# Final stage rebuilt: the last head's output share is accumulated on transposed rows in PSUM, with per-row-tile normalisation and a split last tile

A Trainium2 kernel in raw Bass, reviewed for correctness before it was run.

## The reference

~~~python
import math
import jax, jax.numpy as jnp
from jax import lax
import numpy as np
D_MODEL = 1024
BATCH = 1
SEQ = 512
DEPTH = 2
N_MIXERS = 2
EXPAND = 2
D_INNER = EXPAND * D_MODEL
EPS = 1e-6
HG_DK = 128
HG_HEADS = D_INNER // HG_DK
HG_DV = D_INNER // HG_HEADS
HG_CHUNK = 32
ATT_HEAD_DIM = 128
ATT_HEADS = D_INNER // ATT_HEAD_DIM
DILATED_GROUPS = ((128, 1), (512, 4), (2048, 16))
N_GROUPS = len(DILATED_GROUPS)
ATT_BLOCK = 128
N_BUCKETS = 32
MAX_DISTANCE = 2048
N_A = (DEPTH + 1) // 2
N_B = DEPTH // 2
ATT_IN_COLS = (3 * N_GROUPS + 1) * D_INNER
HG_IN_COLS = 4 * D_INNER
kernel_name = "hgrn2_dilated_swa_interleaved_hybrid"
def rmsnorm(x, g):
    xf = x.astype(jnp.float32)
    y = xf * lax.rsqrt(jnp.mean(xf * xf, axis=-1, keepdims=True) + EPS)
    return (y * g.astype(jnp.float32)).astype(x.dtype)
def proj_cols(u, w, start, width):
    return u @ w[:, start:start + width]
def hgrn2_mixer(u, w_in, lb, norm_g, w_out):
    B, S, _ = u.shape
    W = D_INNER
    q = proj_cols(u, w_in, 0, W)
    f_pre = proj_cols(u, w_in, W, W)
    i_in = proj_cols(u, w_in, 2 * W, W)
    gate = proj_cols(u, w_in, 3 * W, W)
    f = lb + (1.0 - lb) * jax.nn.sigmoid(f_pre.astype(jnp.float32))
    log_f = jnp.log(f)
    k = 1.0 - f
    n_chunks = S // HG_CHUNK
    def chunks(t):
        t = t.astype(jnp.float32).reshape(B, n_chunks, HG_CHUNK, HG_HEADS, -1)
        return t.transpose(1, 0, 3, 2, 4)
    causal = jnp.tril(jnp.ones((HG_CHUNK, HG_CHUNK), dtype=bool))
    def step(state, xs):
        q_c, k_c, lf_c, v_c = xs
        b = jnp.cumsum(lf_c, axis=2)
        b_last = b[:, :, -1:, :]
        q_dec = q_c * jnp.exp(b)
        scores = jnp.einsum('bhcd,bhsd->bhcs', q_dec, k_c * jnp.exp(-b))
        scores = jnp.where(causal, scores, 0.0)
        o = (jnp.einsum('bhcs,bhse->bhce', scores, v_c)
             + jnp.einsum('bhcd,bhde->bhce', q_dec, state))
        state = (jnp.exp(b_last[:, :, 0, :])[..., None] * state
                 + jnp.einsum('bhcd,bhce->bhde', k_c * jnp.exp(b_last - b), v_c))
        return state, o
    s0 = jnp.zeros((B, HG_HEADS, HG_DK, HG_DV), jnp.float32)
    _, o = lax.scan(step, s0, (chunks(q), chunks(k), chunks(log_f), chunks(i_in)))
    o = o.transpose(1, 0, 3, 2, 4).reshape(B, S, HG_HEADS, HG_DV)
    o = o * lax.rsqrt(jnp.mean(o * o, axis=-1, keepdims=True) + EPS)
    o = o.reshape(B, S, D_INNER) * norm_g.astype(jnp.float32)
    y = o * jax.nn.silu(gate.astype(jnp.float32))
    return y.astype(u.dtype) @ w_out
def t5_bucket(dist):
    max_exact = N_BUCKETS // 2
    df = jnp.maximum(dist, 1).astype(jnp.float32)
    large = max_exact + (jnp.log(df / max_exact) / math.log(MAX_DISTANCE / max_exact)
                         * (N_BUCKETS - max_exact)).astype(jnp.int32)
    large = jnp.minimum(large, N_BUCKETS - 1)
    return jnp.where(dist < max_exact, dist, large)
def dilated_group(q, k, v, bias_table, window, dilation):
    B, S, H, E = q.shape
    d = dilation
    L = S // d
    n_blk = -(-L // ATT_BLOCK)
    Lp = n_blk * ATT_BLOCK
    sub_window = window // d
    def by_residue(t):
        t = t.reshape(B, L, d, H, E).transpose(0, 2, 1, 3, 4)
        return jnp.pad(t, ((0, 0), (0, 0), (0, Lp - L), (0, 0), (0, 0)))
    def banded(t):
        t = jnp.pad(t, ((0, 0), (0, 0), (ATT_BLOCK, 0), (0, 0), (0, 0)))
        t = t.reshape(B, d, n_blk + 1, ATT_BLOCK, H, E)
        return jnp.concatenate([t[:, :, :-1], t[:, :, 1:]], axis=3)
    qb = by_residue(q).reshape(B, d, n_blk, ATT_BLOCK, H, E)
    kb = banded(by_residue(k))
    vb = banded(by_residue(v))
    a = jnp.arange(ATT_BLOCK)[:, None]
    c = jnp.arange(2 * ATT_BLOCK)[None, :]
    rel = ATT_BLOCK + a - c
    band = (rel >= 0) & (rel <= sub_window)
    kpos = (jnp.arange(n_blk)[:, None, None] - 1) * ATT_BLOCK + c[None]
    mask = band[None] & (kpos >= 0)
    bucket = t5_bucket(jnp.maximum(rel, 0) * d)
    bias = bias_table[bucket].astype(jnp.float32).transpose(2, 0, 1)
    s = jnp.einsum('brnqhe,brnkhe->brnhqk', qb, kb,
                   preferred_element_type=jnp.float32) * (E ** -0.5) + bias
    s = jnp.where(mask[None, None, :, None], s, -1e30)
    m = jnp.max(s, axis=-1, keepdims=True)
    p = jnp.exp(s - m)
    den = jnp.sum(p, axis=-1)
    o = jnp.einsum('brnhqk,brnkhe->brnqhe', p, vb.astype(jnp.float32))
    o = o / den.transpose(0, 1, 2, 4, 3)[..., None]
    lse = (m[..., 0] + jnp.log(den)).transpose(0, 1, 2, 4, 3)
    o = o.reshape(B, d, Lp, H, E)[:, :, :L].transpose(0, 2, 1, 3, 4).reshape(B, S, H, E)
    lse = lse.reshape(B, d, Lp, H)[:, :, :L].transpose(0, 2, 1, 3).reshape(B, S, H)
    return o, lse
def dilated_attention_mixer(u, w_in, rel_bias, w_out):
    B, S, _ = u.shape
    W = D_INNER
    outs, lses = [], []
    for g, (window, dilation) in enumerate(DILATED_GROUPS):
        base = 3 * g * W
        q = proj_cols(u, w_in, base, W).reshape(B, S, ATT_HEADS, ATT_HEAD_DIM)
        k = proj_cols(u, w_in, base + W, W).reshape(B, S, ATT_HEADS, ATT_HEAD_DIM)
        v = proj_cols(u, w_in, base + 2 * W, W).reshape(B, S, ATT_HEADS, ATT_HEAD_DIM)
        table = rel_bias[:, g * ATT_HEADS:(g + 1) * ATT_HEADS]
        o, lse = dilated_group(q, k, v, table, window, dilation)
        outs.append(o)
        lses.append(lse)
    wts = jax.nn.softmax(jnp.stack(lses, axis=0), axis=0)
    o = jnp.einsum('gbsh,gbshe->bshe', wts, jnp.stack(outs, axis=0)).reshape(B, S, W)
    gate = proj_cols(u, w_in, 3 * N_GROUPS * W, W)
    y = o * jax.nn.silu(gate.astype(jnp.float32))
    return y.astype(u.dtype) @ w_out
def setup_inputs(seed: int = 0) -> dict:
    key = jax.random.key(seed)
    ks = jax.random.split(key, 10)
    f32 = jnp.float32
    x = jax.random.normal(ks[0], (BATCH, SEQ, D_MODEL), f32)
    ln_g = 1.0 + 0.02 * jax.random.normal(ks[1], (DEPTH, D_MODEL), f32)
    hg_w_in = jax.random.normal(ks[2], (N_A, D_MODEL, HG_IN_COLS), f32) * D_MODEL ** -0.5
    hg_lb_logits = 0.1 * jax.random.normal(ks[3], (DEPTH + 1, D_INNER), f32)
    hg_norm_g = 1.0 + 0.02 * jax.random.normal(ks[4], (N_A, D_INNER), f32)
    hg_w_out = jax.random.normal(ks[5], (N_A, D_INNER, D_MODEL), f32) * D_INNER ** -0.5
    att_w_in = jax.random.normal(ks[6], (N_B, D_MODEL, ATT_IN_COLS), f32) * D_MODEL ** -0.5
    att_w_out = jax.random.normal(ks[7], (N_B, D_INNER, D_MODEL), f32) * D_INNER ** -0.5
    rel_bias = 0.2 * jax.random.normal(ks[8], (N_BUCKETS, N_GROUPS * ATT_HEADS), f32)
    final_g = 1.0 + 0.02 * jax.random.normal(ks[9], (D_MODEL,), f32)
    return {"x": x, "ln_g": ln_g, "hg_w_in": hg_w_in, "hg_lb_logits": hg_lb_logits,
            "hg_norm_g": hg_norm_g, "hg_w_out": hg_w_out, "att_w_in": att_w_in,
            "att_w_out": att_w_out, "rel_bias": rel_bias, "final_g": final_g}
def reference(x, ln_g, hg_w_in, hg_lb_logits, hg_norm_g, hg_w_out, att_w_in, att_w_out,
              rel_bias, final_g):
    lower_bounds = jnp.cumsum(jax.nn.softmax(hg_lb_logits.astype(jnp.float32), axis=0), axis=0)
    h = x
    for i in range(DEPTH):
        u = rmsnorm(h, ln_g[i])
        j = i // N_MIXERS
        if i % N_MIXERS == 0:
            y = hgrn2_mixer(u, hg_w_in[j], lower_bounds[i], hg_norm_g[j], hg_w_out[j])
        else:
            y = dilated_attention_mixer(u, att_w_in[j], rel_bias, att_w_out[j])
        h = h + y.astype(h.dtype)
    return rmsnorm(h, final_g)
_drawn_inputs = setup_inputs
def setup_inputs(seed=0):
    import zlib
    import numpy as np
    out = dict(_drawn_inputs(seed))
    spreads = {}
    factors = {}
    for name, (base, spread) in spreads.items():
        noise = np.random.default_rng([zlib.crc32(name.encode()), seed]).standard_normal(out[name].shape)
        drawn = base * np.exp(spread * noise) if base else spread * noise
        out[name] = __import__('jax').numpy.asarray(drawn.astype(out[name].dtype))
    for name, factor in factors.items():
        out[name] = (out[name] * factor).astype(out[name].dtype)
    return out
~~~

## The kernel before

This version passed the check below.

Parts that the change does not touch are left out, as marked.

~~~python
import itertools
from contextlib import ExitStack
import numpy as np
import concourse.bass as bass
from concourse import mybir
F32 = mybir.dt.float32
F32R = mybir.dt.float32r
ALU = mybir.AluOpType
ACT = mybir.ActivationFunctionType
AX = mybir.AxisListType
ds = bass.ds
P = 128
S = 512
D = 1024
W = 2048
KT = D // P
H = W // P
HQ = 4
NQ = H // HQ
ST = S // P
CH = 32
NC = P // CH
GROUPS = 3
RES = 4
BUCKETS = 32
EPS = 1e-6
QSCALE = float(P) ** -0.5
MASKED = -1e30
LN_MAX = 2.0 ** 63
SLOTS = 4
TW = 1024
BANKS = 3
EXT = 384
# ... lines 34 to 66 left out
HG = Layer(0, 0, 0, 3, 1)
AT = Layer(HG.tiles, HG.events, 3 * NQ * HG.groups, 7, GROUPS)
HG_COLS = (1 * W, 0 * W, 3 * W)
AT_COLS = (0, W, 3 * W, 4 * W, 6 * W, 7 * W, 9 * W)
HG_VALUE = (2 * W,)
AT_VALUE = (2 * W, 5 * W, 8 * W)
IN_LOOP = (2, 0, 1)
F_, Q_, G_ = 0, 1, 2
Q0, K0, Q1, K1, Q2, K2, GA = range(7)
LINKS_HG = 4 * 5
LINKS_AT = 4 * 8
CLASSES = 4
MEM = P // CLASSES
PAIR = P + MEM
STEPS = P // (CLASSES * RES)
TILES = [(0, 0)] + [(b, c) for b in range(1, ST) for c in (b - 1, b)] + [(r, g) for g in (1, 2) for r in range(RES)]
NATURAL = 2 * ST - 1
TURNED = NATURAL + RES
BATCHES = [range(i, min(i + 4, TURNED)) for i in range(0, TURNED, 4)]
def program(nc, x, ln_g, hg_w_in, hg_lb, hg_norm, hg_w_out, at_w_in, at_w_out, rel_bias, final_g,
            consts, classes, relmask, out):
    ctx = ExitStack()
    with ctx:
        def sb(name, shape, dt=F32):
            return ctx.enter_context(nc.sbuf_tensor(name, shape, dt))
        def sem(name):
            return ctx.enter_context(nc.semaphore(name))
# ... lines 94 to 97 left out
        ext_dram = nc.dram_tensor("ext_rows", [GROUPS, H, EXT], F32, kind="Internal").ap()
        bias_dram = nc.dram_tensor("bias_tiles", [H, P, 4 * P], F32, kind="Internal").ap()
        nat_dram = nc.dram_tensor("natural_stats", [2, S], F32, kind="Internal").ap()
        res_dram = nc.dram_tensor("residue_stats", [2, S], F32, kind="Internal").ap()
# ... lines 102 to 163 left out
        proj = [ctx.enter_context(nc.psum_tensor(f"proj{i}", [P, S], F32)) for i in range(BANKS)]
        inner = [ctx.enter_context(nc.psum_tensor(f"inner{i}", [P, S], F32)) for i in range(5)]
# ... lines 166 to 171 left out
        bank_free = [sem(f"bank_free{i}") for i in range(BANKS)]
        def sems(names):
            return [sem(n) for n in names.split()]
        ones_ready, ones_r_ready, eps_ready, x_T, x_copied = sems("ones_ready ones_r_ready eps_ready x_T x_copied")
# ... lines 176 to 190 left out
        kend_ready = sem("kend_ready")
        kT_done, kT_ready, U_done, state_ready = sems("kT_done kT_ready U_done state_ready")
        squared, osq_hi_ready, osq_ready = sems("squared osq_hi_ready osq_ready")
        osum_done, orstd_step, orstd_ready = sems("osum_done orstd_step orstd_ready")
        O_done, y_made, y_hi_ready, y_ready = sems("O_done y_made y_hi_ready y_ready")
        nat_done, res_done, nat_logits = sems("nat_done res_done nat_logits")
        res_logits, nat_probs, res_probs, bias_used = sems("res_logits nat_probs res_probs bias_used")
        stat_a, stat_b, merge_in, merge_exp = sems("stat_a stat_b merge_in merge_exp")
        scaled, T_done, T_even, T_odd = sems("scaled T_done T_even T_odd")
        spread_out = sem("spread_out")
        blocks_turned, pT_moved = sems("blocks_turned pT_moved")
        r_moved = [sem(f"r_moved{s}") for s in range(ST)]
        v_moved = [sem(f"v_moved{s}") for s in range(ST)]
        v_turned = [sem(f"v_turned{i}") for i in range(2)]
        fin_T, fin_base, fin_sq, fin_step, fin_rstd, fin_ready = sems("fin_T fin_base fin_sq fin_step fin_rstd fin_ready")
        bias_loaded = [sem("bias_n_loaded"), sem("bias_r_loaded")]
        out_stored = [sem(f"out_stored{i}") for i in range(2 * ST)]
        def head(q, h):
            return q * HQ + h
        def quads(eng, body):
            with eng.Fori(0, NQ - 1) as q:
                body(q, False)
            body(NQ - 1, True)
        def wait_turn(eng, met, signal, value):
            eng.wait_ge(signal, value)
            eng.sem_inc(met, 1)
        def wait_emptied(eng, layer, q, e):
            _, bank, before = layer.event(q, e)
            eng.wait_ge(bank_free[bank], before + 1)
        def wait_tile_done(eng, layer, q, n, last):
            if q is None:
# ... lines 222 to 229 left out
                eng.wait_ge(value_tile_done, count)
            else:
                eng.wait_ge(proj_done, layer.event(q, e)[0] + 1)
        def value_bank(layer, q, e):
            first = 0 if q is None else layer.heads
            if layer is AT and q is None and e < ST:
                return inner[e]
            if layer is AT and q is None and e == 2 * ST - 1:
                return inner[ST]
            if layer is HG and q is None and e == ST - 1:
                return inner[0]
            if layer is AT and q is not None and e == first + 2 * ST - 1:
                return inner[0]
            return proj[layer.event(q, e)[1]]
        def final_bank(t, half):
            return inner[t] if half == 0 else inner[ST] if t == 0 else proj[t - 1]
        FIRST_HALVES = ST * KT // 2
        def second_half(t):
            return FIRST_HALVES + (t + 1) * KT // 2
        block = ctx.enter_context(nc.Block())
        @block.sync
        def _(sp):
            def tile_source(layer, q, kind, group, part, in_loop):
                if kind == "head":
                    cols = (HG_COLS if layer is HG else AT_COLS)[part]
                    return w_in[layer][:, :, ds(head(q, group) * P + cols, P)], KT
                if kind == "value":
                    col = HG_VALUE[0] if layer is HG else AT_VALUE[IN_LOOP[group] if in_loop else group]
                    return w_in[layer][:, 2 * part:2 * part + 2, ds(q * (HQ * P) + col, HQ * P)], 2
                return w_out[layer][:, ds(q * HQ, HQ), part * 2 * P:(part + 1) * 2 * P], HQ
            def load(slot, source, k):
                sp.dma_start(raw[:, slot, :].rearrange("p (k n) -> p k n", k=k), source).then_inc(loaded[slot], 16)
            def load_after(layer, q, n, last):
                number, slot, _ = layer.tile(q, n)
# ... lines 264 to 274 left out
                else:
                    return
                wait_turn(sp, sp_met, w_ready, number + 1)
                load(slot, *tile_source(layer, 0 if where[0] is None else where[0], *where[1:], where[0] is not None))
            def load_x(t):
                sp.dma_start(nat[t].rearrange("p a b -> p (a b)"), x_v[t]).then_inc(x_loaded[t], 16)
            load_x(0)
            sp.dma_start(ident[:, :], consts[:, 0:P]).then_inc(const_loaded[0], 16)
            sp.dma_start(prow[0:16, P:2 * P], ln_g.rearrange("r (h p) -> (r h) p", p=P)).then_inc(const_loaded[3], 16)
            for t in range(1, ST):
                load_x(t)
            for n in range(1, SLOTS):
                load(n, *tile_source(HG, 0, "value", 0, n, False))
            sp.dma_start(prow[0:48, 0:P], hg_lb.rearrange("r (h p) -> (r h) p", p=P)).then_inc(const_loaded[1], 16)
            sp.dma_start(prow[48:64, 0:P], hg_norm.rearrange("r (h p) -> (r h) p", p=P)).then_inc(const_loaded[2], 16)
            sp.dma_start(causal[:, :, :].rearrange("p a b -> p (a b)"), consts[:, P:3 * P]).then_inc(const_loaded[4], 16)
            sp.dma_start(restart[:, :], consts[:, 3 * P:3 * P + S]).then_inc(const_loaded[4], 16)
            sp.dma_start(ext_sb, relmask).then_inc(const_loaded[6], 16)
            sp.dma_start(same_class[:, :], classes).then_inc(const_loaded[7], 16)
            with nc.allow_non_contiguous_dma("bias table with the heads on partitions"):
                sp.dma_start(relb_sb, rel_bias.rearrange("b (g h) -> h (b g)", g=GROUPS)).then_inc(const_loaded[5], 16)
            for layer in (HG, AT):
                for n in range(layer.pro):
                    load_after(layer, None, n, False)
                def body(q, last):
                    for n in range(layer.quad_tiles(last)):
                        load_after(layer, q, n, last)
                quads(sp, body)
            sp.wait_ge(O_done, 2 * H)
            sp.dma_start(fg_bc, final_g.rearrange("(a d) -> a d", a=1).broadcast_to([P, D])).then_inc(const_loaded[0], 16)
            for i in range(2 * ST):
                sp.wait_ge(fin_ready, i + 1)
                sp.dma_start(out_v[i // 2, :, (i % 2) * S:(i % 2 + 1) * S], nat[i // 2][:, i % 2, :])\
                    .then_inc(out_stored[i], 16)
            for s in out_stored:
                sp.wait_ge(s, 16)
            sp.wait_ge(ext_stored, 16)
        @block.gpsimd
        def _(pool):
            nc.gpsimd.memset(ones[:, :], 1.0).then_inc(ones_ready, 1)
            def load_bias(g):
                pool.dma_start(bias_n[:, :], bias_dram[ds(g, 1), :, 0:2 * P].rearrange("a p n -> p (a n)"))\
                    .then_inc(bias_loaded[0], 16)
                pool.dma_start(bias_r[:, :], bias_dram[ds(g, 1), :, 2 * P:2 * P + PAIR].rearrange("a p n -> p (a n)"))\
                    .then_inc(bias_loaded[1], 16)
            pool.wait_ge(const_loaded[5], 16)
            pool.wait_ge(const_loaded[6], 16)
# ... lines 322 to 396 left out
        def _(pe):
# ... lines 398 to 403 left out
            def head_tile(layer, q, n, half, first=False):
                number, slot, _ = layer.tile(q, n)
                _, bank, before = layer.event(q, n)
                if half == 0:
                    pe.wait_ge(w_ready, number + 1)
                    pe.wait_ge(bank_free[bank], before)
                for k in range(half * KT // 2, (half + 1) * KT // 2):
# ... lines 411 to 416 left out
            def values(layer, q, group, s, half):
# ... lines 418 to 422 left out
                for i in range(2 * half, 2 * half + 2):
                    number, slot, _ = layer.tile(q, first + i)
                    if s == 0:
                        pe.wait_ge(w_ready, number + 1)
                    for k in (2 * i, 2 * i + 1):
                        if q is None and s == 0:
# ... lines 429 to 436 left out
            def value_step(layer, group, k, s):
                number, slot, _ = layer.tile(None, 4 * group + k // 2)
                e = 4 * group + s
                _, bank, before = layer.event(None, e)
                if layer is HG and s == 0:
                    pe.wait_ge(w_ready if k % 2 else half_w_ready, k // 2 + 1)
                elif k % 2 == 0 and s == 0:
                    pe.wait_ge(w_ready, number + 1)
                if layer is HG and k % 4 == 0:
                    pe.wait_ge(raw_ready, k + s + 1)
# ... lines 447 to 460 left out
            def feature_sum():
                pe.wait_ge(sq_added, KT - 1)
                nc.tensor.matmul(p_ss[:, :], ones[:, :], sq_sum[:, :], start=True, stop=True).then_inc(feature_sums, 1)
            def out_column(layer, q, tile, event, c, heads):
                number, slot, _ = layer.tile(q, tile)
                _, bank, before = layer.event(q, event)
                pe.wait_ge(w_ready, number + 1)
                pe.wait_ge(bank_free[bank], before)
                for k in heads:
                    if c == 0:
                        pe.wait_ge(y_ready, (0 if layer is HG else H) + head(q, k) + 1)
                    at = (2 * k + c % 2) * P
                    ins = split_matmuls(proj[bank], lambda a: w[a][:, slot, at:at + P],
                                        lambda b: y[b][:, k, :], k == heads[0], k == heads[-1])
                ins.then_inc(proj_done, 1)
            def final_transposes(k):
                wait_emptied(pe, AT, NQ - 1, AT.heads + KT + k)
                for t in range(ST if k < KT // 2 else 1):
                    final_transpose(t, k)
                if k == KT - 1:
                    for t in range(1, ST):
                        for kk in range(KT // 2, KT):
                            final_transpose(t, kk)
            def final_transpose(t, k):
                nc.tensor.transpose(final_bank(t, k // 4)[:, (k % 4) * P:(k % 4 + 1) * P],
                                    hT[:, k, t * P:(t + 1) * P], ident[:, :]).then_inc(fin_T, 1)
            def out_projection(layer, q, last):
                tile = layer.heads + (0 if last else layer.pro)
                for c in range(KT):
                    out_column(layer, q, tile + c // 2, tile + c + (KT if last else 0), c, (HQ - 1,) if last else range(HQ))
                    if last and layer is AT and c >= 2:
                        final_transposes(c - 2)
                    if last and layer is HG and c == 5:
                        value_step(AT, 0, 0, 0)
                        value_step(AT, 0, 0, 1)
            pe.wait_ge(ones_ready, 1)
            for _ in range(13):
                nc.tensor.matmul(proj[2][:, 0:P], ones[:, :], ones[:, :], start=True, stop=True)
            pe.wait_ge(const_loaded[0], 16)
            def idle_products(n):
                for _ in range(n):
                    nc.tensor.matmul(proj[2][:, 0:P], ones[:, :], ones[:, :], start=True, stop=True)
            def x_transposes(half, t):
                n = ST * half + t
                if half == 0:
                    pe.wait_ge(x_loaded[t], 16)
                if n >= 3:
# ... lines 508 to 513 left out
            pe.wait_ge(const_loaded[3], 16)
            nc.tensor.transpose(p_ss[:, 64:80], prow[0:16, P:2 * P], ident[0:16, 0:16]).then_inc(gain_T, 1)
            idle_products(8)
            x_transposes(0, 1)
# ... lines 518 to 533 left out
            pe.wait_ge(diag_ready, 1)
            nc.tensor.matmul(p_ss[:, :], ones[:, :], y_f[:, :], start=True, stop=True).then_inc(rstd_spread, 1)
            for k in (3, 4):
                for s in range(ST):
# ... lines 538 to 540 left out
            pe.wait_ge(x_copied, 2 * ST)
            nc.tensor.transpose(inner[1][:, 0:64], prow[0:64, 0:P], ident[0:64, 0:64]).then_inc(param_T, 1)
            for k in (5, 6, 7):
                for s in range(ST):
# ... lines 545 to 586 left out
            def norm_sum(g):
                pe.wait_ge(osq_ready, g + 1)
                nc.tensor.matmul(p_ss[:, :], ones_r[:, :], osq["hi"], start=True, stop=False)
                nc.tensor.matmul(p_ss[:, :], ones_r[:, :], osq["lo"], start=False, stop=True).then_inc(osum_done, 1)
            def recurrence(g, h, half):
                if half == 0:
# ... lines 593 to 708 left out
                        if half == 2 * K1:
                            natural_logits(q, h)
                        elif half == 2 * GA and h == 0:
                            residue_logits(head(q, h), q, h)
                for half in range(KT if last else 2 * AT.pro):
                    if last:
                        out_column(AT, q, AT.heads + half // 2, AT.heads + half, half, range(HQ - 1))
                        attention(head(q, HQ - 1), q, HQ - 1, half - 1, last)
                    else:
                        if half == 2 * (2 * ST - 1):
                            pe.wait_ge(res_logits, head(q, HQ - 1) + 1)
                        values(AT, q, half // 8, half // 2 % 4, half % 2)
                        attention(head(q, HQ - 1), q, HQ - 1, half - 1, last)
                out_projection(AT, q, last)
            quads(pe, at_body)
            final_transposes(KT - 2)
            final_transposes(KT - 1)
        @block.scalar
        def _(act):
            def split_hi(layer, q, n, last):
                number, slot, use = layer.tile(q, n)
                if layer is AT and last and n + SLOTS >= layer.quad_tiles(True):
                    return
                act.wait_ge(loaded[slot], use * 16 + 32)
                wait_tile_done(act, layer, q, n, last)
                nc.scalar.activation(w["hi"][:, slot, :], raw[:, slot, :], ACT.Copy).then_inc(hi_ready, 1)
            def copy_values(layer, q, group, e):
                _, bank, _ = layer.event(q, e)
                number = layer.event(q, e)[0]
                act.wait_ge(proj_done, number + 1)
                s = (e - (0 if q is None else layer.heads)) % ST
                raw_u = q is None and group < 2
# ... lines 741 to 751 left out
            def move_values(q, group, e, s, bank):
# ... lines 753 to 761 left out
                nc.scalar.activation(staged(q, group, s), value_bank(AT, q, e)[:, :], ACT.Copy,
                                     scale=cols[:, 8 + s:9 + s] if raw_u else 1.0).then_inc(bank_free[bank], 1)
            def u_high(which, k):
                wait_tile_done(act, AT if which else HG, None, 4 * which + k // 2, False)
                act.wait_ge(u_made, which * KT + k + 1)
                nc.scalar.activation(u["hi"][:, k, :], tmp[:, k % 2, :], ACT.Copy).then_inc(u_hi_ready, 1)
            def raw_high(k):
                wait_emptied(act, HG, NQ - 1, HG.heads + KT + k)
                nc.scalar.activation(u["hi"][:, k, :], hT[:, k, :], ACT.Copy, scale=param[:, 64 + KT + k:65 + KT + k])\
                    .then_inc(raw_hi_ready, 1)
            def square_column(k):
                if k >= 3:
                    act.wait_ge(sq_added, k - 2)
                nc.scalar.activation(tmp[:, k % 2, :] if k else sq_sum[:, :], hT[:, k, :], ACT.Square).then_inc(sq_ready, 1)
            def first_hi(k):
                half = slice((k % 2) * S, (k % 2 + 1) * S)
                act.wait_ge(gain_ready, 1)
                act.wait_ge(loaded[k // 2], 16)
                nc.scalar.activation(w["hi"][:, k // 2, half], raw[:, k // 2, half], ACT.Copy,
                                     scale=param[:, 64 + k:65 + k]).then_inc(hi_ready if k % 2 else half_hi_ready, 1)
            act.dma_start(raw[:, 0, :].rearrange("p (k n) -> p k n", k=2),
                          w_in[HG][:, 0:2, HG_VALUE[0]:HG_VALUE[0] + HQ * P]).then_inc(loaded[0], 16)
# ... lines 784 to 791 left out
            def x_square(t):
                act.wait_ge(x_loaded[t], 16)
                if t > 1:
                    act.wait_ge(x_squared, t - 1)
                nc.scalar.activation(spare[t], nat[t], ACT.Square, accum_out=cols[:, t:t + 1]).then_inc(x_squared, 1)
            x_square(0)
            x_high(0)
# ... lines 799 to 810 left out
            act.wait_ge(x_squared, ST)
            nc.scalar.activation(cols[:, 4:8], cols[:, 0:4], ACT.Ln, scale=1.0 / D, bias=eps[:, :]).then_inc(x_rstd_step, 1)
            x_high(5)
            act.wait_ge(x_rstd_step, 1)
            nc.scalar.activation(cols[:, 8:12], cols[:, 4:8], ACT.Exp, scale=-0.5).then_inc(x_rstd, 1)
            x_high(6)
            first_hi(4)
            first_hi(5)
            x_high(7)
            act.wait_ge(rstd_spread, 1)
            nc.scalar.activation(rstd[:, :], p_ss[:, :], ACT.Copy).then_inc(rstd_ready, 1)
            first_hi(6)
            first_hi(7)
# ... lines 824 to 858 left out
            act.wait_ge(ones_ready, 1)
            nc.scalar.activation(ones_r[:, :], ones[:, :], ACT.Copy).then_inc(ones_r_ready, 1)
            raw_value_events_hg()
            act.wait_ge(lb_step, 3)
# ... lines 863 to 867 left out
            def square(g):
                act.wait_ge(O_done, g + 1)
                nc.scalar.activation(enb[:, :], p_O[:, :], ACT.Square).then_inc(squared, 1)
                act.wait_ge(squared, g + 1)
                nc.scalar.activation(osq["hi"], enb[:, :], ACT.Copy).then_inc(osq_hi_ready, 1)
# ... lines 873 to 885 left out
            def hg_body(q, last):
                for h in range(HQ):
# ... lines 888 to 895 left out
                    act.wait_ge(sigf_step, g + 1)
                    nc.scalar.activation(ef[:, :], ef[:, :], ACT.Exp, scale=-1.0).then_inc(sigf_ready, 1)
                    split_hi(HG, q, 3 * h + F_, last)
                    act.wait_ge(f_ready, g + 1)
# ... lines 900 to 904 left out
                    if h:
                        out_rstd(before)
                    nc.scalar.activation(enb[:, :], bb[:, :], ACT.Exp, scale=-1.0).then_inc(eb_ready, 1)
                    split_hi(HG, q, 3 * h + Q_, last)
                    if h:
                        y_high(before, h - 1)
                    number, bank, _ = HG.event(q, 3 * h + G_)
                    act.wait_ge(proj_done, number + 1)
                    nc.scalar.activation(eg[:, :], proj[bank][:, :], ACT.Exp, scale=-1.0).then_inc(sigma_step, 1)
                    split_hi(HG, q, 3 * h + G_, last)
                    if h == HQ - 1:
# ... lines 916 to 938 left out
            act.wait_ge(feature_sums, 1)
            nc.scalar.activation(rstd[:, :], p_ss[:, :], ACT.Ln, scale=1.0 / D, bias=eps[:, :]).then_inc(rstd_step, 1)
            act.wait_ge(rstd_step, 1)
            nc.scalar.activation(rstd[:, :], rstd[:, :], ACT.Exp, scale=-0.5).then_inc(rstd_ready, 1)
            split_hi(AT, None, 3, False)
            raw_value_events()
            value_events(AT, None, 2, 0)
            act.wait_ge(ext_stored, 16)
            def exps(g, first, logits, signal):
                act.wait_ge(logits, g + 1)
                for b in range(ST):
                    i = first + b
                    n = P if i == 0 else 2 * P if i < ST else PAIR
                    nc.scalar.activation(probs[:, i, 0:n], probs[:, i, 0:n], ACT.Exp, bias=negm[:, i:i + 1],
                                         accum_out=stat[:, i // ST, 1, b:b + 1]).then_inc(signal, 1)
            natural = [d.rearrange("k (b p) -> p (k b)", p=P) for d in (nat_dram, res_dram)]
            residue = [[d[k:k + 1, :].rearrange("k (m c r) -> (k c) m r", c=CLASSES, r=RES) for k in range(2)]
                       for d in (nat_dram, res_dram)]
            def store_natural(g):
                act.wait_ge(nat_probs, 4 * g + 4)
                act.dma_start(natural[0], stat[:, 0, :, :].rearrange("p k b -> p (k b)"),
                              allow_slow_non_contiguous=True).then_inc(stat_a, 16)
            def load_natural(g):
                act.wait_ge(stat_a, 48 * g + 16)
# ... lines 963 to 968 left out
            def load_residue(g):
                act.wait_ge(stat_b, 48 * g + 32)
                act.dma_start(stat_o[:, 0, :, :].rearrange("p k b -> p (k b)"), natural[1],
                              allow_slow_non_contiguous=True).then_inc(stat_b, 16)
            def merge_exps(g):
                act.wait_ge(merge_in, g + 1)
                nc.scalar.activation(merge[:, :, :, :], both[:, :, :, :], ACT.Exp).then_inc(merge_exp, 1)
            def copy_odd():
                act.wait_ge(T_done, 2)
                nc.scalar.activation(pT[:, BATCHES[1][0]:BATCHES[1][-1] + 1, :],
                                     p_T[1][:, :].rearrange("p (a b) -> p a b", b=P), ACT.Copy).then_inc(T_odd, 1)
            def at_body(q, last):
                for h in range(HQ):
                    g, before = head(q, h), head(q, h - 1) if h else None
                    for i in range(7):
# ... lines 984 to 997 left out
                        if i == GA:
                            nc.scalar.activation(eg[:, :], proj[bank][:, :], ACT.Exp, scale=-1.0).then_inc(sigma_step, 1)
                            if last and h == HQ - 1:
                                store_residue(g)
# ... lines 1002 to 1026 left out
                    value_events(AT, q, 0, 0)
                    first = AT.heads + ST
                    split_hi(AT, q, first, False)
                    split_hi(AT, q, first + 1, False)
                    act.wait_ge(O_done, H + g + 1)
                    for s in range(ST - 1):
                        copy_values(AT, q, IN_LOOP[1], first + s)
                    split_hi(AT, q, first + 2, False)
                    y_high(g + H, HQ - 1)
                    split_hi(AT, q, first + 3, False)
                    copy_values(AT, q, IN_LOOP[1], first + ST - 1)
                    value_events(AT, q, 2, 0)
                for n in range(AT.quad_tiles(last) - 4, AT.quad_tiles(last)):
                    split_hi(AT, q, n, last)
            quads(act, at_body)
            act.wait_ge(fin_T, FIRST_HALVES)
            for t in range(ST):
                nc.scalar.activation(raw[:, t, 0:S], final_bank(t, 0)[:, :], ACT.Square,
                                     accum_out=cols[:, t:t + 1]).then_inc(fin_sq, 1)
            act.wait_ge(fin_base, 1)
            for t in range(ST):
                act.wait_ge(fin_T, second_half(t))
                nc.scalar.activation(raw[:, t, S:2 * S], final_bank(t, 1)[:, :], ACT.Square,
                                     accum_out=cols[:, 4 + t:5 + t]).then_inc(fin_sq, 1)
                act.wait_ge(fin_sq, ST + t + 1)
                nc.scalar.activation(cols[:, 8 + t:9 + t], cols[:, 4 + t:5 + t], ACT.Ln, scale=1.0 / D,
                                     bias=cols[:, t:t + 1]).then_inc(fin_step, 1)
                act.wait_ge(fin_step, t + 1)
                nc.scalar.activation(cols[:, 12 + t:13 + t], cols[:, 8 + t:9 + t], ACT.Exp, scale=-0.5).then_inc(fin_rstd, 1)
        @block.vector
        def _(dve):
            def split_lo(layer, q, n, last):
                if layer is AT and last and n + SLOTS >= layer.quad_tiles(True):
                    return
                number, slot, _ = layer.tile(q, n)
                dve.wait_ge(hi_ready, number + SLOTS + 1)
                nc.vector.tensor_tensor(w["lo"][:, slot, :], raw[:, slot, :], w["hi"][:, slot, :].bitcast(F32),
                                        ALU.subtract).then_inc(w_ready, 1)
            def first_lo(k):
                half = slice((k % 2) * S, (k % 2 + 1) * S)
                dve.wait_ge(hi_ready if k % 2 else half_hi_ready, k // 2 + 1)
                nc.vector.scalar_tensor_tensor(out=w["lo"][:, k // 2, half], in0=raw[:, k // 2, half],
                                               scalar=param[:, 64 + k:65 + k], in1=w["hi"][:, k // 2, half].bitcast(F32),
                                               op0=ALU.mult, op1=ALU.subtract)\
                    .then_inc(w_ready if k % 2 else half_w_ready, 1)
            def norm(which):
                dve.wait_ge(rstd_ready, which + 1)
                for k in range(KT + 1):
# ... lines 1075 to 1080 left out
                    if k:
                        dve.wait_ge(u_hi_ready, which * KT + k)
                        nc.vector.tensor_tensor(u["lo"][:, k - 1, :], tmp[:, (k - 1) % 2, :],
                                                u["hi"][:, k - 1, :].bitcast(F32), ALU.subtract).then_inc(u_ready, 1)
                    if which and k and k % 2 == 0:
                        split_lo(AT, None, 4 + k // 2 - 1, False)
                    if not which and k == 2:
                        split_lo(HG, None, 0, False)
                    if not which and k == KT - 2:
                        dve.wait_ge(param_T, 1)
                        nc.vector.tensor_copy(param[:, 0:64], inner[1][:, 0:64]).then_inc(param_ready, 1)
            def raw_low(k):
                dve.wait_ge(raw_hi_ready, KT + k + 1)
# ... lines 1094 to 1097 left out
            def add_squares(k):
                dve.wait_ge(sq_ready, k + 1)
                if k > 1:
                    dve.wait_ge(sq_added, k - 1)
                nc.vector.tensor_tensor(sq_sum[:, :], sq_sum[:, :], tmp[:, k % 2, :], ALU.add).then_inc(sq_added, 1)
            nc.vector.memset(eps[:, :], EPS).then_inc(eps_ready, 1)
            def block(t, n):
                half, tile = n // ST, n % ST
                return t[:, 4 * half:4 * half + 4, tile * P:(tile + 1) * P]
            def x_low(n):
                dve.wait_ge(raw_hi_ready, n + 1)
                nc.vector.tensor_tensor(block(u["lo"], n), inner[1 + n % 3][:, :].rearrange("p (a b) -> p a b", b=P),
                                        block(u["hi"], n).bitcast(F32), ALU.subtract).then_inc(raw_ready, 1)
            def x_copy(n):
                nc.vector.tensor_copy(block(hT, n), inner[1 + n % 3][:, :].rearrange("p (a b) -> p a b", b=P))\
# ... lines 1113 to 1174 left out
            dve.wait_ge(const_loaded[7], 16)
            def gate(layer, q, h, g, event):
                _, bank, _ = layer.event(q, event)
                dve.wait_ge(sigma_ready, g + 1)
                nc.vector.tensor_tensor(sg[:, :], proj[bank][:, :], eg[:, :], ALU.mult).then_inc(bank_free[bank], 1)
            def bound(t, signal):
                nc.vector.tensor_scalar(t[:, :], t[:, :], LN_MAX, None, ALU.min).then_inc(signal, 1)
# ... lines 1182 to 1208 left out
            def decays(link, q, h, g, low_before):
                number, bank, _ = HG.event(q, 3 * h + Q_)
                chunk = lambda t: t[:, :].rearrange("p (b j c) -> p b j c", b=ST, j=NC)
                A = chunk(eb)[:, :, :, CH - 1:CH]
# ... lines 1213 to 1353 left out
            nc.vector.tensor_tensor(picked, rstd[:, :].rearrange("p (t n) -> p t n", t=ST),
                                    ident[:, :].unsqueeze(1).broadcast_to([P, ST, P]), ALU.mult).then_inc(rcol_step, 1)
            dve.wait_ge(rcol_step, 1)
            nc.vector.tensor_reduce(cols[:, 8:8 + ST], picked, AX.X, ALU.add).then_inc(rcol_ready, 1)
            split_lo(AT, None, 3, False)
            norm(1)
            for n in range(8, AT.pro):
                split_lo(AT, None, n, False)
            def biases(g, first, tile, done, loaded_, banks, signal, link):
                dve.wait_ge(loaded_, 16 * g + 16)
                for i in range(2):
                    dve.wait_ge(done, 2 * g + i + 1)
                    if first == 0 and i == 0:
                        nc.vector.tensor_tensor(probs[:, 0, 0:P], banks[0][:, 0:P], tile[:, P:2 * P], ALU.add)
# ... lines 1368 to 1422 left out
            def at_output(g):
                dve.wait_ge(O_done, H + g + 1)
                nc.vector.tensor_tensor(y_f[:, :], p_O[:, :], sg[:, :], ALU.mult).then_inc(y_made, 1)
            def at_body(q, last):
                links = 0
# ... lines 1428 to 1472 left out
                    copy_even(2)
                    add_out(AT, q, AT.heads + 6, 6)
                    at_output(g)
                    y_low(g + H, HQ - 1)
                    add_out(AT, q, AT.heads + 7, 7)
                else:
                    turn_blocks(g)
                    spread_classes(link, g)
                    for n in range(ST + 2):
                        split_lo(AT, q, AT.heads + n, last)
                    at_output(g)
                    split_lo(AT, q, AT.heads + ST + 2, last)
                    y_low(g + H, HQ - 1)
                    for n in range(ST + 3, AT.pro):
                        split_lo(AT, q, AT.heads + n, last)
                out_shares(AT, q, last)
                assert links == LINKS_AT, links
            quads(dve, at_body)
            dve.wait_ge(const_loaded[0], 32)
            dve.wait_ge(fin_sq, ST)
            nc.vector.tensor_scalar(cols[:, 0:ST], cols[:, 0:ST], 1.0 / D, EPS, ALU.mult, ALU.add).then_inc(fin_base, 1)
            for t in range(ST):
                dve.wait_ge(fin_rstd, t + 1)
                for i in range(2):
                    nc.vector.scalar_tensor_tensor(out=nat[t][:, i, :], in0=final_bank(t, i)[:, :],
                                                   scalar=cols[:, 12 + t:13 + t], in1=fg_bc[:, i * S:(i + 1) * S],
                                                   op0=ALU.mult, op1=ALU.mult).then_inc(fin_ready, 1)
def bucket_of(dist):
    exact = BUCKETS // 2
    df = np.maximum(dist, 1).astype(np.float32)
    octaves = np.log(df / np.float32(exact)) / np.float32(np.log(2048 / exact))
    large = exact + (octaves * np.float32(BUCKETS - exact)).astype(np.int32)
    return np.where(dist < exact, dist, np.minimum(large, BUCKETS - 1))
def distance(g, e):
    window, dilation = ((128, 1), (512, 4), (2048, 16))[g]
    apart = 2 * P - 1 - e
    dist = apart * (1, RES, RES * CLASSES)[g]
    return dist if apart >= 0 and dist % dilation == 0 and dist <= window else None
def bias_runs():
    for g in range(GROUPS):
        seen = [e for e in range(EXT) if distance(g, e) is not None]
        for bucket, run in itertools.groupby(seen, lambda e: int(bucket_of(np.array(distance(g, e))))):
# ... lines 1515 to 1530 left out
def kernel(**inputs):
# ... lines 1532 to 1542 left out
    args = [nc.dram_tensor(n, v.shape, F32, kind="ExternalInput").ap() for n, v in arrays.items()]
    out = nc.dram_tensor("out", (S, D), F32, kind="ExternalOutput").ap()
# ... lines 1545 to 1548 left out
~~~

## The change

The last attention head's output projection no longer goes through feature-major PSUM columns that VectorE adds into `hT` before the final transposes. Instead, TensorE transposes `hT` into eight row-major banks and accumulates the last head's split products onto them, so each bank ends with finished rows of the residual stream. ScalarE then squares each row tile and derives its rstd as soon as that tile is ready, while VectorE scales and SP stores. For the last row tile, VectorE applies the gain to the first half early, and ScalarE applies the rstd and stores that half.

~~~diff
--- before.py
+++ after.py
@@ -202,8 +202,9 @@
         r_moved = [sem(f"r_moved{s}") for s in range(ST)]
         v_moved = [sem(f"v_moved{s}") for s in range(ST)]
         v_turned = [sem(f"v_turned{i}") for i in range(2)]
         fin_T, fin_base, fin_sq, fin_step, fin_rstd, fin_ready = sems("fin_T fin_base fin_sq fin_step fin_rstd fin_ready")
+        fin_gained, fin_scaled = sems("fin_gained fin_scaled")
         bias_loaded = [sem("bias_n_loaded"), sem("bias_r_loaded")]
         out_stored = [sem(f"out_stored{i}") for i in range(2 * ST)]
         def head(q, h):
             return q * HQ + h
@@ -241,12 +242,13 @@
             if layer is AT and q is not None and e == first + 2 * ST - 1:
                 return inner[0]
             return proj[layer.event(q, e)[1]]
         def final_bank(t, half):
-            return inner[t] if half == 0 else inner[ST] if t == 0 else proj[t - 1]
-        FIRST_HALVES = ST * KT // 2
-        def second_half(t):
-            return FIRST_HALVES + (t + 1) * KT // 2
+            if t < 2:
+                return (inner[0], inner[1], inner[2], inner[4])[2 * t + half]
+            if t == 2 and half == 0:
+                return inner[3]
+            return proj[AT.event(NQ - 1, AT.heads + KT - 4 + 2 * (t - 2) + half)[1]]
         block = ctx.enter_context(nc.Block())
         @block.sync
         def _(sp):
             def tile_source(layer, q, kind, group, part, in_loop):
@@ -301,10 +303,11 @@
                         load_after(layer, q, n, last)
                 quads(sp, body)
             sp.wait_ge(O_done, 2 * H)
             sp.dma_start(fg_bc, final_g.rearrange("(a d) -> a d", a=1).broadcast_to([P, D])).then_inc(const_loaded[0], 16)
-            for i in range(2 * ST):
-                sp.wait_ge(fin_ready, i + 1)
+            own = [i for i in range(2 * ST) if i != 2 * ST - 2]
+            for n, i in enumerate(own):
+                sp.wait_ge(fin_ready, n + 1)
                 sp.dma_start(out_v[i // 2, :, (i % 2) * S:(i % 2 + 1) * S], nat[i // 2][:, i % 2, :])\
                     .then_inc(out_stored[i], 16)
             for s in out_stored:
                 sp.wait_ge(s, 16)
@@ -472,25 +475,50 @@
                     at = (2 * k + c % 2) * P
                     ins = split_matmuls(proj[bank], lambda a: w[a][:, slot, at:at + P],
                                         lambda b: y[b][:, k, :], k == heads[0], k == heads[-1])
                 ins.then_inc(proj_done, 1)
-            def final_transposes(k):
-                wait_emptied(pe, AT, NQ - 1, AT.heads + KT + k)
-                for t in range(ST if k < KT // 2 else 1):
-                    final_transpose(t, k)
-                if k == KT - 1:
-                    for t in range(1, ST):
-                        for kk in range(KT // 2, KT):
-                            final_transpose(t, kk)
-            def final_transpose(t, k):
-                nc.tensor.transpose(final_bank(t, k // 4)[:, (k % 4) * P:(k % 4 + 1) * P],
-                                    hT[:, k, t * P:(t + 1) * P], ident[:, :]).then_inc(fin_T, 1)
+            def stream_rows(t, half, ks):
+                bank = final_bank(t, half)
+                for k in ks:
+                    if half == 1 and k == KT - 1 and t == 0:
+                        wait_emptied(pe, AT, NQ - 1, AT.heads + k)
+                    at = (k % 4) * P
+                    nc.tensor.matmul(bank[:, at:at + P], hT[:, k, t * P:(t + 1) * P], ident[:, :], is_transpose=True,
+                                     start=(k % 4 == 0), stop=False, skip_group_check=True)
+            def last_head_rows(t, half):
+                h = HQ - 1
+                first = AT.heads + 2 * half
+                slot = AT.tile(NQ - 1, first)[1]
+                if t == 0:
+                    pe.wait_ge(w_ready, AT.tile(NQ - 1, first + 1)[0] + 1)
+                rows_of = slice(t * P, (t + 1) * P)
+                for n, (a, b) in enumerate((("hi", "hi"), ("hi", "lo"), ("lo", "hi"))):
+                    ins = nc.tensor.matmul(final_bank(t, half)[:, :].rearrange("p (i n) -> p i n", i=2),
+                                           y[a][:, h, rows_of], w[b][:, slot:slot + 2, 2 * h * P:2 * (h + 1) * P],
+                                           start=False, stop=(n == 2), skip_group_check=True)
+                ins.then_inc(fin_T, 1)
+            def final_rows():
+                low, high, last_column = range(KT // 2), range(KT // 2, KT - 1), (KT - 1,)
+                for k in range(KT - 1):
+                    wait_emptied(pe, AT, NQ - 1, AT.heads + k)
+                for t in range(2):
+                    stream_rows(t, 0, low)
+                    stream_rows(t, 1, high)
+                pe.wait_ge(y_ready, 2 * H)
+                for t in range(ST):
+                    if t >= 2:
+                        stream_rows(t, 0, low)
+                        stream_rows(t, 1, high)
+                    last_head_rows(t, 0)
+                    stream_rows(t, 1, last_column)
+                    last_head_rows(t, 1)
             def out_projection(layer, q, last):
+                if last and layer is AT:
+                    final_rows()
+                    return
                 tile = layer.heads + (0 if last else layer.pro)
                 for c in range(KT):
                     out_column(layer, q, tile + c // 2, tile + c + (KT if last else 0), c, (HQ - 1,) if last else range(HQ))
-                    if last and layer is AT and c >= 2:
-                        final_transposes(c - 2)
                     if last and layer is HG and c == 5:
                         value_step(AT, 0, 0, 0)
                         value_step(AT, 0, 0, 1)
             pe.wait_ge(ones_ready, 1)
@@ -720,10 +748,8 @@
                         values(AT, q, half // 8, half // 2 % 4, half % 2)
                         attention(head(q, HQ - 1), q, HQ - 1, half - 1, last)
                 out_projection(AT, q, last)
             quads(pe, at_body)
-            final_transposes(KT - 2)
-            final_transposes(KT - 1)
         @block.scalar
         def _(act):
             def split_hi(layer, q, n, last):
                 number, slot, use = layer.tile(q, n)
@@ -1038,22 +1064,28 @@
                     value_events(AT, q, 2, 0)
                 for n in range(AT.quad_tiles(last) - 4, AT.quad_tiles(last)):
                     split_hi(AT, q, n, last)
             quads(act, at_body)
-            act.wait_ge(fin_T, FIRST_HALVES)
-            for t in range(ST):
-                nc.scalar.activation(raw[:, t, 0:S], final_bank(t, 0)[:, :], ACT.Square,
-                                     accum_out=cols[:, t:t + 1]).then_inc(fin_sq, 1)
-            act.wait_ge(fin_base, 1)
-            for t in range(ST):
-                act.wait_ge(fin_T, second_half(t))
-                nc.scalar.activation(raw[:, t, S:2 * S], final_bank(t, 1)[:, :], ACT.Square,
-                                     accum_out=cols[:, 4 + t:5 + t]).then_inc(fin_sq, 1)
-                act.wait_ge(fin_sq, ST + t + 1)
+            def final_square(t, half, done):
+                act.wait_ge(fin_T, done)
+                nc.scalar.activation(raw[:, t, half * S:(half + 1) * S], final_bank(t, half)[:, :], ACT.Square,
+                                     accum_out=cols[:, 4 * half + t:4 * half + t + 1]).then_inc(fin_sq, 1)
+            def final_rstd(t, squares):
+                act.wait_ge(fin_base, t + 1)
+                act.wait_ge(fin_sq, squares)
                 nc.scalar.activation(cols[:, 8 + t:9 + t], cols[:, 4 + t:5 + t], ACT.Ln, scale=1.0 / D,
                                      bias=cols[:, t:t + 1]).then_inc(fin_step, 1)
                 act.wait_ge(fin_step, t + 1)
                 nc.scalar.activation(cols[:, 12 + t:13 + t], cols[:, 8 + t:9 + t], ACT.Exp, scale=-0.5).then_inc(fin_rstd, 1)
+            for t in range(ST):
+                final_square(t, 0, 2 * t + 1)
+                final_square(t, 1, 2 * t + 2)
+                final_rstd(t, 2 * t + 2)
+            act.wait_ge(fin_gained, 1)
+            act.wait_ge(fin_rstd, ST)
+            nc.scalar.activation(nat[ST - 1][:, 0, :], y_f[:, :], ACT.Copy, scale=cols[:, 12 + ST - 1:12 + ST]).then_inc(fin_scaled, 1)
+            act.wait_ge(fin_scaled, 1)
+            act.dma_start(out_v[ST - 1, :, 0:S], nat[ST - 1][:, 0, :]).then_inc(out_stored[2 * ST - 2], 16)
         @block.vector
         def _(dve):
             def split_lo(layer, q, n, last):
                 if layer is AT and last and n + SLOTS >= layer.quad_tiles(True):
@@ -1484,20 +1516,33 @@
                     split_lo(AT, q, AT.heads + ST + 2, last)
                     y_low(g + H, HQ - 1)
                     for n in range(ST + 3, AT.pro):
                         split_lo(AT, q, AT.heads + n, last)
-                out_shares(AT, q, last)
+                if not last:
+                    out_shares(AT, q, last)
                 assert links == LINKS_AT, links
             quads(dve, at_body)
+            def final_base(t):
+                dve.wait_ge(fin_sq, 2 * t + 1)
+                nc.vector.tensor_scalar(cols[:, t:t + 1], cols[:, t:t + 1], 1.0 / D, EPS, ALU.mult, ALU.add)\
+                    .then_inc(fin_base, 1)
+            def final_scale(t, i):
+                dve.wait_ge(fin_rstd, t + 1)
+                nc.vector.scalar_tensor_tensor(out=nat[t][:, i, :], in0=final_bank(t, i)[:, :],
+                                               scalar=cols[:, 12 + t:13 + t], in1=fg_bc[:, i * S:(i + 1) * S],
+                                               op0=ALU.mult, op1=ALU.mult).then_inc(fin_ready, 1)
+            def final_gain(done):
+                dve.wait_ge(fin_T, done)
+                nc.vector.tensor_tensor(y_f[:, :], final_bank(ST - 1, 0)[:, :], fg_bc[:, 0:S], ALU.mult).then_inc(fin_gained, 1)
             dve.wait_ge(const_loaded[0], 32)
-            dve.wait_ge(fin_sq, ST)
-            nc.vector.tensor_scalar(cols[:, 0:ST], cols[:, 0:ST], 1.0 / D, EPS, ALU.mult, ALU.add).then_inc(fin_base, 1)
-            for t in range(ST):
-                dve.wait_ge(fin_rstd, t + 1)
-                for i in range(2):
-                    nc.vector.scalar_tensor_tensor(out=nat[t][:, i, :], in0=final_bank(t, i)[:, :],
-                                                   scalar=cols[:, 12 + t:13 + t], in1=fg_bc[:, i * S:(i + 1) * S],
-                                                   op0=ALU.mult, op1=ALU.mult).then_inc(fin_ready, 1)
+            for t in range(ST - 1):
+                final_base(t)
+                if t == ST - 2:
+                    final_gain(2 * (ST - 1) + 1)
+                final_scale(t, 0)
+                final_scale(t, 1)
+            final_base(ST - 1)
+            final_scale(ST - 1, 1)
 def bucket_of(dist):
     exact = BUCKETS // 2
     df = np.maximum(dist, 1).astype(np.float32)
     octaves = np.log(df / np.float32(exact)) / np.float32(np.log(2048 / exact))
~~~

## The check

The check is the build for the chip, then a run in the instruction-level simulator with its race detector on. The run must end, and the outputs must be finite and agree with the reference within bounds. The ways it can end:

A. it passes
B. a data race: two accesses to the same memory (SBUF, PSUM or DRAM) that nothing orders, a PSUM bank conflict among them
C. a semaphore race: a wait that different increments can meet, or an increment or clear that is not ordered with a wait and can change what the wait sees
D. deadlock or hang: instructions wait on each other for ever, whether the build finds the cycle, the simulator stops, or the run times out
E. NaN or inf turns up in an output or on the way
F. wrong values: finite, but they differ from the reference by more than the check allows
G. a read of memory that was never written or still holds another tile's data, or an access out of bounds
H. the build refuses the kernel: no space, an operand or instruction that the hardware rules do not allow, or a check of the builder such as low-precision accumulation
I. the chip stops the program with an error

## The review, before the run

**Banks and their release.** `final_bank` names eight distinct banks: inner 0, 1, 2, 4, 3, then the proj banks of events `AT.heads+5`, `+6` and `+7`. Three consecutive events over `BANKS = 3` should fall on three different banks. `final_rows` first waits for events 0..6 to be emptied. Event 7 is waited for at t=0 in `stream_rows`, before `hT[:, 7]` is read and before its bank is reused at t=3.

Inner 0, 1, 2 and 4 are written before `pe.wait_ge(y_ready, 2 * H)`. VectorE runs `copy_even(2)` before `add_out(..., 6)`, and TensorE's attention products need the other copies first. Inner 3 waits for `y_ready`, which fits it being `p_O`; that definition is hidden.

**Accumulation bits.** Each bank gets one start, at k=0 or k=4, and the other transposes find clear bits and overwrite. All four column blocks are written before `last_head_rows` accumulates on that bank. In half 1, k=7 comes before `last_head_rows(t, 1)`. The Trainium skill's PSUM page says an fp32 transpose sets the bits, so the products add.

**Operands.** The out tile is [P, 4 heads, 256], so columns `2*h*P:2*(h+1)*P` with h=3 are 768..1023, which is right. Tile counts appear to be multiples of four, so the slot pairs are 0–1 and 2–3. The output [P, 2, 256] fills one bank.

**Counts.**
- `fin_T` rises to 8 in order, and the waits `2t+1` and `2t+2` match. `final_gain` waits for 7, which is (3,0).
- `fin_sq` rises by two per tile. `final_base(t)` waits for `2t+1`, and `final_rstd` for `fin_base` t+1 and `fin_sq` 2t+2.
- `fin_ready` gets seven increments for the seven entries of `own`. `out_stored[6]` is signalled by ScalarE's DMA.
- The eight dropped `proj_done` increments have no remaining waiter in the visible code. `out_shares` is skipped for the same events.

**Deadlock.** `add_out(7)` comes after `y_low`, and TensorE waits for `y_ready` before event 7. TensorE waits on neither ScalarE's nor VectorE's final results, so there is no cycle through TensorE in the final stage.

**SBUF.** Squares go to `raw` only after the `w_ready` waits that precede `fin_T`. `y_f` is overwritten after `y_low`, which followed ScalarE's read. The two halves of `nat[3]` are written by different engines at disjoint bytes, and ScalarE waits for `fin_scaled` before its DMA. `nat[0]` is now written while TensorE still reads `y`, which is safe unless hidden allocations alias them.

**Least trusted place: the bank of (3,0).** It has two readers, released by the same event:
- ScalarE: `final_square(3, 0, 7)` waits for `fin_T >= 7`, after `final_rstd(2)`, which needs `fin_base >= 3`.
- VectorE: `final_gain(7)` runs after `final_base(2)`, waits for `fin_T >= 7`, then reads `final_bank(ST - 1, 0)[:, :]`.

`final_base(2)`, issued before the gain, already supplies `fin_base = 3`, so ScalarE need not wait for the gain. VectorE has waited only for `fin_sq >= 5`, and the square of (3,0) is the seventh. `fin_gained` is waited for only later, before the final Copy. Neither read is ordered before the other, in either direction.

Both reads cover all 128 partitions of one bank. The PSUM page says any two engines on one bank and quadrant at once collide, reads against reads included. Every other bank is ordered: `final_scale` waits for `fin_rstd`, which follows ScalarE's squares. Waiting for `fin_sq >= 7` in `final_gain` would close a cycle here, because ScalarE's squares of tile 3 do not depend on it but the gain sits before `final_scale(2, ...)` only by choice; so that wait is in fact free of deadlock and merely delays tile 2. It is absent.

The open question is whether the detector counts two reads of one bank as a bank conflict. No visible earlier stage has an unordered ScalarE/VectorE read pair on one bank: `gate` waits for `sigma_ready`, and `x_low` for `raw_hi_ready`.

Chances: A 30, B 58, C 1, D 2, E 1, F 4, G 1, H 2, I 1.

Forecast: B

## The result

The version failed with a data race.

~~~text
PsumBankConflict: PSUM bank conflict (core 0): Activation READ(proj0) and the earlier DVE READ(proj0) both use PSUM bank 0, partitions 0-31, and nothing orders them: the earlier instruction is DVE instruction #1411 and engine Activation is only synchronized with DVE instructions through #1410. Two engines may not access one 2048-byte PSUM bank within the same 32-partition quadrant at the same time, reads included and whether or not their bytes overlap (here partitions 0-127 on DVE and 0-127 on Activation): the bank is one single-ported RAM per partition and the hardware does not arbitrate. On trn2 the NEFF runs to completion and NRT reports TRAINIUM_NC_ERROR_TYPE_PSUM_COLLISION (NRT_EXEC_COMPLETED_WITH_ERR, code 1004), a colliding read can return corrupted data and a colliding Activation or DVE write is mostly dropped; measured for every pairing of a PE write, an Activation read or write and a DVE read or write in one block, clean across quadrants and across banks. Order the two with a semaphore wait, or put them on different banks. (neuron-cc's scheduler fences such pairs, in a pass concourse does not run; Tile serializes the accesses to each PSUM bank.)
Prior Instruction I-9472 : DVE TensorTensor wait:S[fin_T]>=7 out=[dt.float32@y_f_set:[[512, 128], [1, 512]]] in=[dt.float32@proj0_set:[[512, 128], [1, 512]], dt.float32@v0_set:[[2048, 128], [1, 512]]] op=AluOpType.mult  update:S[fin_gained]++1
Current Instruction I-7614 : ACT Activation wait:S[fin_T]>=7 out=[dt.float32@raw_set+3072:[[4096, 128], [1, 512]], dt.float32@cols_set+3:[[16, 128], [1, 1]]] in=[dt.float32@proj0_set:[[512, 128], [1, 512]], 0, 1, 0] func=ActivationFunctionType.Square  update:S[fin_sq]++1
~~~

## The repair

A later version passed the same check. Against the failing version:

~~~diff
--- before.py
+++ after.py
@@ -1525,28 +1525,27 @@
                 dve.wait_ge(fin_sq, 2 * t + 1)
                 nc.vector.tensor_scalar(cols[:, t:t + 1], cols[:, t:t + 1], 1.0 / D, EPS, ALU.mult, ALU.add)\
                     .then_inc(fin_base, 1)
             def final_scale(t, i):
                 dve.wait_ge(fin_rstd, t + 1)
                 nc.vector.scalar_tensor_tensor(out=nat[t][:, i, :], in0=final_bank(t, i)[:, :],
                                                scalar=cols[:, 12 + t:13 + t], in1=fg_bc[:, i * S:(i + 1) * S],
                                                op0=ALU.mult, op1=ALU.mult).then_inc(fin_ready, 1)
             def final_gain(done):
-                dve.wait_ge(fin_T, done)
+                dve.wait_ge(fin_sq, done)
                 nc.vector.tensor_tensor(y_f[:, :], final_bank(ST - 1, 0)[:, :], fg_bc[:, 0:S], ALU.mult).then_inc(fin_gained, 1)
             dve.wait_ge(const_loaded[0], 32)
+            final_base(0)
             for t in range(ST - 1):
-                final_base(t)
-                if t == ST - 2:
-                    final_gain(2 * (ST - 1) + 1)
                 final_scale(t, 0)
+                final_base(t + 1)
                 final_scale(t, 1)
-            final_base(ST - 1)
+            final_gain(2 * (ST - 1) + 1)
             final_scale(ST - 1, 1)
 def bucket_of(dist):
     exact = BUCKETS // 2
     df = np.maximum(dist, 1).astype(np.float32)
     octaves = np.log(df / np.float32(exact)) / np.float32(np.log(2048 / exact))
     large = exact + (octaves * np.float32(BUCKETS - exact)).astype(np.int32)
     return np.where(dist < exact, dist, np.minimum(large, BUCKETS - 1))
 def distance(g, e):
     window, dilation = ((128, 1), (512, 4), (2048, 16))[g]
~~~

## Why

**The fault.** Two engines read the PSUM bank of the last row tile's first half, `final_bank(3, 0)`, and the same event releases both.

- ScalarE calls `final_square(t, 0, 2 * t + 1)`. At t = 3 this is `act.wait_ge(fin_T, 7)` followed by a Square over the whole bank.
- VectorE calls `final_gain(2 * (ST - 1) + 1)`, which does `dve.wait_ge(fin_T, done)` with done = 7 and then multiplies the whole bank by `fg_bc`.

`fin_T` reaches 7 when TensorE finishes `last_head_rows(3, 0)`. That orders each reader after the writer. It does not order the readers against each other.

**No other semaphore orders them.** From ScalarE's side, the last wait on VectorE before the square is in `final_rstd(2)`: `act.wait_ge(fin_base, t + 1)`, so `fin_base >= 3`. `final_base(2)` supplies that increment, and in the failing code it is the VectorE instruction immediately before the gain. This matches the message: the gain is DVE instruction #1411, and Activation is synchronized only through #1410.

From VectorE's side, `final_base(2)` has waited for `fin_sq >= 5`. ScalarE adds two per tile, so the square of (3, 0) is the seventh increment. VectorE therefore does not know that the square is over. `fin_gained` comes too late to help, because ScalarE waits for it only after `final_rstd(3)`.

Both instructions in the message carry `wait:S[fin_T]>=7` and read `proj0` over partitions 0-127. The checker counts read against read in one bank and quadrant as a conflict.

In the kernel before the change, VectorE's reads of the final banks waited for `fin_rstd`, and ScalarE increments `fin_rstd` only after squaring both halves of that tile. `final_scale` keeps that order. The new early gain step does not.

**The repair.** Two of its edits each give an order.

- `final_gain` now does `dve.wait_ge(fin_sq, done)` with done still 7. The seventh `fin_sq` increment is the square of (3, 0) itself. It also implies `fin_T >= 7`, because ScalarE waited for that first.
- The VectorE sequence changes. `final_base(t + 1)` now sits between `final_scale(t, 0)` and `final_scale(t, 1)`, and the gain follows the loop. At t = 2 the loop runs `final_base(3)`, which waits for `fin_sq >= 2 * 3 + 1 = 7`. The gain comes after it on the same engine, so in this order VectorE has already waited for the square.

Either edit alone should remove this conflict by the code; neither was run alone. With only the wait changed in the failing order there is no cycle. The square of (3, 0) needs `fin_base >= 3`, which `final_base(2)` gives before the gain, and `fin_T >= 7`, which comes from TensorE. VectorE would only hold tile 2's scaling back until that square.

This is a cure and not a silencing: VectorE's read really starts after ScalarE's read has completed. The price is that gain and square no longer overlap. Moving `final_base(0)` before the loop only follows from the new sequence.

**Not settled.** The failing run stopped at this conflict, so it says nothing of later faults. The repaired version passed, and its diff touches only this VectorE sequence. That supports the rest of the change, namely the bank map, the accumulation onto transposes and the counts. No times are shown, so neither the cost of the lost overlap nor the gain of the whole change is known.

## On a chip

Yes, if the two reads overlap in time on the chip, which becomes likely when both engines are waiting on `fin_T` and are released together. The Trainium skill's PSUM page reports that a ScalarE read and a VectorE read in one bank and quadrant at the same time raise `PSUM_COLLISION` (status 1004) and mostly return wrong data, which here could corrupt the sum of squares or the gained half. No chip run of this kernel is shown.

## The review in hindsight

The review was right, and it named the exact pair. The deciding step was to ask, for the bank of (3,0), what each reader had last heard from the other: "VectorE has waited only for `fin_sq >= 5`, and the square of (3,0) is the seventh", and `final_base(2)` already meets ScalarE's wait before the gain. That is the #1410 and #1411 of the message.

It left open "whether the detector counts two reads of one bank as a bank conflict" and kept 30 for a pass. The message settles this: reads are included.

One sentence is flawed. It says that a wait for `fin_sq >= 7` "would close a cycle here" and then that it "is in fact free of deadlock". The second half is correct. From other engines the square of (3,0) needs only `fin_base >= 3`, issued before the gain, and `fin_T >= 7` from TensorE.

## What to carry to other kernels

When a change lets a second engine read a PSUM bank earlier, check it against the bank's other readers as well as its writer. Two engines released by the same producer semaphore are ordered after the producer, but that semaphore does not order them against each other, and two unordered reads of one bank and quadrant by different engines count as a conflict. For each pair, write down the highest count each engine has waited for on the other, and compare it with the count the other's access produces.
